# A change to a kernel

A Trainium2 kernel in raw Bass. Each change is traced through the code before it is run; then its result is given, and at the end why.

## The inputs

From the reference program:

~~~python
D_MODEL = 1024
BATCH = 1
SEQ = 512
DEPTH = 1
CTX_LEN = 256
GRID_W = 64
W_R = 1280
H_R = 5
BW = W_R // H_R
LRU_C = 8.0
CONV_R = 4
CONV_R_LEFT = 2
W_G = 1024
H_G = 8
GC = W_G // H_G
CHUNK = 128
D_FF = 2816
N_MOD = 6
EPS = 1e-6
OFF_RX = 0
OFF_RG = OFF_RX + W_R
OFF_U = OFF_RG + W_R
OFF_V = OFF_U + W_G
OFF_GR = OFF_V + W_G
OFF_GG = OFF_GR + D_MODEL
N_IN = OFF_GG + D_MODEL
_first_inputs = first_inputs
_narrow_inputs = first_inputs
CHUNK_2 = 64
SSM_WIDTH = 512
SSM_GROUP = 16
SSM_GROUPS = SSM_WIDTH // SSM_GROUP
SSM_STATE = 64
DT_MIN = 1e-3
DT_MAX = 1e-1
ATT_HEADS = 8
HEAD_DIM = 128
ATT_WIDTH = ATT_HEADS * HEAD_DIM
Q_BLOCK = 128
N_BRANCHES = 2
IN_SPLITS = (
    SSM_WIDTH,
    SSM_WIDTH + ATT_WIDTH,
    SSM_WIDTH + 2 * ATT_WIDTH,
    SSM_WIDTH + 3 * ATT_WIDTH,
    SSM_WIDTH + 3 * ATT_WIDTH + ATT_HEADS,
    SSM_WIDTH + 3 * ATT_WIDTH + ATT_HEADS + D_MODEL,
)
IN_COLS = SSM_WIDTH + 3 * ATT_WIDTH + ATT_HEADS + N_BRANCHES * D_MODEL
def setup_inputs(seed=0):
    out = dict(first_inputs(seed))
    for name, value in second_inputs(seed + 1).items():
        if name != "x":
            out[name + "_2"] = value
    return out
def setup_inputs(seed=0):
    import zlib
    import numpy as np
    out = dict(_drawn_inputs(seed))
    spreads = {}
    factors = {'mix_norm_g_2': 8.0,
     'ssm_a_re_2': 64.0,
     'ssm_a_im_2': 64.0,
     'ssm_log_step_2': 64.0,
     'ssm_b_re_2': 64.0,
     'ssm_b_im_2': 64.0,
     'ssm_c_re_2': 64.0,
     'ssm_c_im_2': 64.0,
     'fox_forget_bias_2': 4.307,
     'q_norm_g_2': 8.0,
     'k_norm_g_2': 8.0,
     'ffn_norm_g_2': 8.0,
     'peer_w_query_2': 3.311,
     'peer_sub_keys_2': 3.299,
     'peer_u_2': 3.655,
     'peer_v_2': 3.305}
    for name, (base, spread) in spreads.items():
        noise = np.random.default_rng([zlib.crc32(name.encode()), seed]).standard_normal(out[name].shape)
        drawn = base * np.exp(spread * noise) if base else spread * noise
        out[name] = __import__('jax').numpy.asarray(drawn.astype(out[name].dtype))
    for name, factor in factors.items():
        out[name] = (out[name] * factor).astype(out[name].dtype)
    return out
~~~

## The kernel

This version passes the check below. Parts that the changes do not touch are left out, as marked.

~~~python
import math
from contextlib import ExitStack
import numpy as np
import concourse.bass as bass
from concourse import mybir
F32 = mybir.dt.float32
F32R = mybir.dt.float32r
U32 = mybir.dt.uint32
ACT = mybir.ActivationFunctionType
ALU = mybir.AluOpType
AX = mybir.AxisListType.X
P = 128
T, TC = 512, 256
TX = T + TC
D = 1024
KD = D // P
# ... lines 17 to 45 left out
VECS = [("c2", 2 * KD), ("bmod", 48), ("g1", KD), ("convw", NR * KR), ("convb", NR), ("lam", 2 * NR),
        ("ba", 2 * NR), ("bx", 2 * NR), ("gv", HG), ("g2", KD), ("fcw", NF * 9), ("fcb", NF), ("gfin", KD),
        ("mixg", KD), ("are", NS), ("aim", NS), ("lstep", NS), ("dskip", KS), ("fbias", 1), ("qg", 1),
        ("kg", 1), ("ffng", KD), ("eps", 1)]
VCOL, _at = {}, 0
for _n, _w in VECS:
# ... lines 52 to 57 stand in the diff
PICKS_AT = (28, 36, 45, 54)
SPREAD_OF = [[n for n in range(T // 4) if n // SPREADS == j - SPREAD_AT] for j in range(PK)]
STAGES = []
def stage(name, signals, split=True, reader=None):
    STAGES.append((name, signals, split, reader))
for _u in range(16):
    stage(f"moda{_u}", ["T"], False)
for _u in range(NR):
    stage(f"rx{_u}", ["B", "BT"], True, lambda k, u=_u: ("pad_ready", 2 * u + k + 1))
for _n in range(2 * NR):
    stage(f"gates{_n}", ["B", "B", "B", "BT"], False, lambda k, n=_n: ("gate_tanh", 4 * n + k + 1))
    for _k in range(MODB[_n], MODB[_n + 1]):
        stage(f"modb{_k}", ["T"], False)
# ... lines 71 to 105 left out
def projection(name, bank="B"):
# ... lines 107 to 111 left out
        stage(name, [bank + "T"], True, lambda k: (sem, n + 1))
# ... lines 113 to 152 left out
TILE, BLOCK, USED, DONE, READ, FREED, HALF, WHOLE_OF, LOW = {}, {}, [], [], [], [], [], [], []
# ... lines 154 to 156 left out
    TILE[_name], BLOCK[_name], HIGH[_name] = len(USED), len(DONE), len(HIGH_DONE)
# ... lines 158 to 180 left out
def wait(eng, sem, value):
    if value > 0:
        eng.wait_ge(sem, value)
def chain(eng, sem, base=0):
    done = [0]
    def link(ins):
        done[0] += 1
        ins.then_inc(sem, 1)
        eng.wait_ge(sem, base + done[0])
        return ins
    return link
def lanes(eng, sem, count, base=0):
    done = [0]
    def link(ins):
        done[0] += 1
        ins.then_inc(sem, 1)
        wait(eng, sem, base + done[0] - count + 1)
        return ins
    return link
def build(nc, io):
    with ExitStack() as ctx:
        sems = {}
        def S(name):
            if name not in sems:
                sems[name] = ctx.enter_context(nc.semaphore(name))
            return sems[name]
        def sb(name, cols, dt=F32):
            return ctx.enter_context(nc.sbuf_tensor(name, [P, cols], dt))
# ... lines 209 to 211 left out
        ones, ident, iota, maskt = sb("ones", P), sb("ident", P), sb("iota", P), sb("mask", P)
# ... lines 213 to 215 left out
        B = 12288
        def ar(name, at, chunks, w=T, dt=F32):
            assert at + chunks * w <= ARENA
            t = nc.alloc_sbuf_tensor_at(name, [P, chunks * w], dt, offset=base + 4 * at)
            return t[:, :].rearrange("p (c w) -> p c w", w=w)
        psum = ctx.enter_context(nc.psum_tensor("psum", [P, 8, T], F32))
# ... lines 222 to 224 left out
        def V(name):
            return vec[:, VCOL[name]:VCOL[name] + dict(VECS)[name]]
# ... lines 227 to 229 left out
        def sm(w, dt=F32):
            a = small[:, taken[0]:taken[0] + w]
            taken[0] += w
            assert taken[0] <= 1024
            return a
        def t3(a, w):
            return a.rearrange("p (c w) -> p c w", w=w)
        def both(name, at, chunks, w=T):
            return ar(name + "_hi", at, chunks, w, F32R), ar(name + "_lo", at + chunks * w, chunks, w, F32R)
        mod = mod_t[:, :].rearrange("p (n k) -> p n k", k=2)
        x = ar("x", 0, KD)
        h = both("h", 4096, KD)
        xc, hc = ar("xc", B, KD, TX), both("hc", B + 6144, KD, TC)
        nrm = [[ar(f"n{j}_{k}", at + k * w, 1, w)[:, 0, :] for k in range(6)]
               for j, (at, w) in enumerate(((B + 10240, TX), (B + 23552, T), (B + 23552, T), (B + 20480, T)))]
        pads = [ar(f"pad{k}", B + 14848 + k * 784, 1, 774)[:, 0, :] for k in range(2)]
        xr = ar("xr", B + 17000, NR, TX)
        lw, la, lb = (ar(name, B + 5120 + k * 5 * TX, 5, TX) for k, name in enumerate(("lw", "la", "lb")))
        y = ar("y", B, NR)
        rr, ri, lq = ar("rr", 0, 2, TX), ar("ri", 2 * TX, 2, TX), ar("lq", B + 24680, 1, TX)[:, 0, :]
        cs, yb = ar("cs", 4 * TX, 1, TC)[:, 0, :], ar("yb", 4 * TX + TC, 1)[:, 0, :]
# ... lines 251 to 255 left out
        mg, mt, mgs = ar("mg", B, KD), ar("mt", B + 23552, 4), both("mgs", B + 5120, KD)
        ffs = both("ffs", B, NFH)
        ffp = [ar(f"ffpad{k}", B + 11264 + 672 * k, GH + 2, GW + 2) for k in range(2)]
        fcv = psum[:, 6:8, :]
# ... lines 260 to 265 stand in the diff
        qT, gaT = ar("qT", B + 4096, HEADS), ar("gaT", B + 8192, KD)
        ysh, ysl = both("ys", B + 12288, KS)
        mg2, turned = ar("mg2", B + 16384, KD), ar("turned", B + 17408, 4)
        outw, statew = ar("outw", B + 19456, 3, 2 * P), ar("statew", B + 20480, 3, SW)
        ysk, ht = ar("ysk", B + 24320, 1)[:, 0, :], ar("ht", B + 24832, 4)
        gl = ar("gl", B + 20480, 4)
        kT, vt2 = ar("kT", B, HEADS), ar("vt2", B + 12288, NB, D)
# ... lines 273 to 287 left out
        eq, prod = (ar(n, B + 16400 + k * 2048, 1, 2048)[:, 0, :] for k, n in enumerate(("eq", "prod")))
        picksT = ar("picksT", B + 20496, 3)
        hot_a, hot_b = ar("hot_a", B + 16400, 4), ar("hot_b", B + 18448, 4)
        parked = [ar(f"stage{k}", B + k * PK * TG, PK, TG) for k in range(2)]
# ... lines 292 to 298 stand in the diff
        sp2, sp4n, hba, hbx = (sm(2 * NR) for _ in range(4))
        vss, vsd, vrs = sm(NB), sm(NB), sm(NB)
        sc = [sm(NS) for _ in range(12)]
        s_step, s_mag, s_cos, s_sin = (sm(NS) for _ in range(4))
        cr, ci = sm(NS), sm(NS)
        pw = sm(10 * 2 * NS).rearrange("p (l k s) -> p l k s", k=2, s=NS)
        nmx, rs, rrs = sm(2 * NB), sm(2 * NB), sm(2 * NB)
        dcol, gsum, grec = sm(KS), sm(PH), sm(PH)
        epsc = V("eps")
        def slot(t, lo, n):
            return ring_t[:, t % R * D + lo:t % R * D + lo + n]
        def wchunk(t, k, w=P):
            return slot(t, k * w, w)
        def whl(e, k, w=P):
            at = e % RH * D + k * w
# ... lines 314 to 318 left out
        def bank(b, n=T):
# ... lines 320 to 336 left out
        def tile_used(eng, t):
            eng.wait_ge(S("pe_done"), USED[t])
# ... lines 339 to 342 left out
        def _(sp):
            def fetch(t, src, n=D):
                if t >= R:
                    name, count = FREED[t - R]
                    sp.wait_ge(S(name), count)
                sp.dma_start(slot(t, 0, n), src).then_inc(S(f"tile_loaded{t % R}"), 16)
            def stream(stage, name, n, w=D):
                for u in range(n):
# ... lines 351 to 357 stand in the diff
                for k in range(MODB[n], MODB[n + 1]):
                    fetch(TILE[f"modb{k}"], io["w_modb"][k])
            stream("rg", "w_rg", NR)
            stream("v", "w_v", 8)
            stream("u", "w_u", HG)
            fetch(TILE["mix"], io["w_sT"])
            sp.wait_ge(S("yr_ready"), NR)
            sp.dma_start(bsrow, io["bsrow"]).then_inc(S("bsrow_loaded"), 16)
            for n in range(KD):
                fetch(TILE[f"gr{n}"], io["w_gr"][n])
                fetch(TILE[f"map{2 * n}"], io["w_ssm"][2 * n][:, 0:2 * P], 2 * P)
                for k in range(2):
                    fetch(TILE[f"pr{n}"] + k, io["w_pr"][n][:, 5 * P * k:5 * P * (k + 1)], 5 * P)
                fetch(TILE[f"gg{n}"], io["w_gg"][n])
                fetch(TILE[f"map{2 * n + 1}"], io["w_ssm"][2 * n + 1][:, 0:2 * P], 2 * P)
                fetch(TILE[f"pg{n}"], io["w_pg"][n])
                if n == 1:
                    sp.wait_ge(S("yg_ready"), HG)
                    sp.dma_start(x, io["xT"]).then_inc(S("xres_loaded"), 16)
# ... lines 377 to 387 left out
            def state(c):
# ... lines 389 to 394 left out
                sp.dma_start(outw[:, c % 3, :], io["w_ssm"][c][:, 2 * P:4 * P]).then_inc(S(f"state_loaded{c % 3}"), 16)
# ... lines 396 to 401 left out
            for n, name in enumerate(BESIDE + AFTER):
                if n == 3:
                    sp.wait_ge(S("norm_done"), 3 * KD)
# ... lines 405 to 419 left out
            for k in range(2):
                sp.dma_start(keys_w[:, k, :], io["w_keys"][k]).then_inc(S("keys_loaded"), 16)
# ... lines 422 to 451 left out
            for n in range(KD):
                sp.wait_ge(S("eo_read"), n + 1)
                sp.dma_start(io["out"][n * P:(n + 1) * P, :], x[:, n, :]).then_inc(S("stored"), 16)
            sp.wait_ge(S("stored"), 16 * KD)
        @block.tensor
        def _(pe):
            PE = S("pe_done")
            def mm(out, lhsT, rhs, first, last, **kw):
                return nc.tensor.matmul(out, lhsT, rhs, start=first, stop=last, **kw)
# ... lines 461 to 482 left out
            def column_sums(k, first, banks, roots, c):
                if c == 0:
                    pe.wait_ge(S("sd_done"), roots)
                for j, bk in enumerate(banks):
                    n = first + c * len(banks) + j
                    pe.wait_ge(S("sq_ready"), n + 1)
                    mm(psum[:, bk, :], ones[:, :], nrm[k][n % 2], c == 0, c == KD - 1).then_inc(S("sq_used"), 1)
            def summed(stage, k, first, banks, roots, **kw):
                for n in range(KD + 2):
                    if n < KD:
                        ready = {**kw, "ready": kw["ready"] if n == 0 else None}
# ... lines 494 to 527 stand in the diff
                src = 2 * ((n % NR) // 2)
                for g in range(2):
                    for part, (lo, hi) in enumerate(((0, T), (T, TX))):
                        b = BLOCK[f"gates{n}"] + 2 * g + part
                        block_free(pe, b)
                        for k in range(2):
# ... lines 534 to 543 stand in the diff
                        pe.wait_ge(S(read), NB)
                    for kg in range(4):
                        e = HALF[TILE[f"{stage}{4 * half + kg}"]]
                        halves_here(pe, e)
                        for kk in range(2):
                            k = 2 * kg + kk
                            wh, wl = whl(e, kk, 512)
                            for tb in range(NB):
                                xh, xl = (a[:, k, tb * P:(tb + 1) * P] for a in h)
                                mm(psum[:, 4 + tb, :], xh, wh, k == 0, False)
                                mm(psum[:, 4 + tb, :], xh, wl, False, False)
                                last = mm(psum[:, 4 + tb, :], xl, wh, False, k == KD - 1)
# ... lines 556 to 597 left out
            def states_in(c):
                pe.wait_ge(S(f"state_loaded{c % 3}"), 32 * (c // 3 + 1))
                wait(pe, S("xs_read"), 4 * c)
# ... lines 601 to 604 left out
            def states_out(c):
                if c % 4 == 0:
                    wait(pe, S("ys_read"), c // 4)
# ... lines 608 to 612 left out
            def head_sum(n):
# ... lines 614 to 616 left out
                mm(bank(b), ones[:, :], ht[:, n % 2, :], True, True).then_inc(PE, 1)
# ... lines 618 to 654 left out
            def scores(hd):
                pe.wait_ge(S("qk_normed"), HEADS + hd + 1)
                for qb in range(NB):
# ... lines 658 to 661 left out
                    mm(bank(b)[:, qb * P:nk], ident[:, :], maskt[:, :], False, True).then_inc(PE, 1)
# ... lines 663 to 698 left out
            def turn_picks(tb):
                pe.wait_ge(S("picks_ready"), tb + 1)
                wait(pe, S("picksT_ready"), tb)
# ... lines 702 to 748 left out
        def _(act):
            A = nc.scalar.activation
            next_high = [0]
            def high(e):
                t = WHOLE_OF[e]
                tile_here(act, t)
                if e >= RH:
                    tile_used(act, WHOLE_OF[e - RH])
                A(whl(e, 0, size[t])[0], slot(t, 0, size[t]), ACT.Copy).then_inc(S("high_ready"), 1)
            def high_after(t):
                while next_high[0] < len(WHOLE_OF) and WHOLE_OF[next_high[0]] <= t + RH:
# ... lines 760 to 766 stand in the diff
            A(sp[3], sp[2], ACT.Ln).then_inc(S("sp_ln"), 1)
            A(s_step, V("lstep"), ACT.Exp).then_inc(S("s5_act"), 1)
            act.wait_ge(S("s5_dve"), 1)
            A(s_mag, sc[0], ACT.Exp).then_inc(S("s5_act"), 1)
            act.wait_ge(S("s5_dve"), 2)
            A(s_sin, sc[1], ACT.Sin).then_inc(S("s5_act"), 1)
# ... lines 773 to 788 stand in the diff
                wait(act, S("xr_ready"), n - 1)
                block_here(act, b)
                A(pad[:, 2:2 + T], bank(b), ACT.Copy).then_inc(S("pad_ready"), 1)
                block_here(act, b + 1)
                A(pad[:, T + 5:T + 5 + TC], bank(b + 1, TC), ACT.Copy).then_inc(S("pad_ready"), 1)
                high_after(TILE[f"rx{n}"])
            act.wait_ge(S("sp_done"), 1)
            act.wait_ge(S("xr_ready"), NR)
            for n in range(2 * NR):
                j = n % 5
                r_n, i_n = rr[:, n % 2, :], ri[:, n % 2, :]
                wait(act, S("lru_in"), n - 1)
                for g, (dst, bias) in enumerate(((r_n, hba), (i_n, hbx))):
                    for part, (lo, hi) in enumerate(((0, T), (T, TX))):
                        b = BLOCK[f"gates{n}"] + 2 * g + part
# ... lines 804 to 810 stand in the diff
                if n == 2 * NR - 1:
                    high_after(TILE[f"rg0"] - 1)
                if j == 4:
                    for k in range(5):
                        act.wait_ge(S("a_ready"), n - 4 + k + 1)
                        A(lw[:, k, :], lw[:, k, :], ACT.Sqrt).then_inc(S("root"), 1)
            act.wait_ge(S("lru_done"), 2 * NR)
            for n in range(NR):
                b = BLOCK[f"rg{n}"]
                block_here(act, b)
                wait(act, S("yr_ready"), n - 3)
                A(gt[:, n % 4, :], bank(b), ACT.Gelu_apprx_tanh).then_inc(S("rg_gelu"), 1)
                high_after(TILE[f"rg{n}"])
# ... lines 824 to 830 left out
            for n in range(HG):
# ... lines 832 to 837 left out
                if n < NB:
                    wait(act, S("v_sq"), n)
                    A(vjunk, vtok[:, n, :], ACT.Square, accum_out=vss[:, n:n + 1]).then_inc(S("v_sq"), 1)
                if n == NB:
                    act.wait_ge(S("v_sq"), NB)
                    A(vsd, vss, ACT.Sqrt, scale=1.0 / W_G, bias=epsc).then_inc(S("v_sd"), 1)
            high_after(TILE["mix"])
            act.wait_ge(S("yr_ready"), NR)
            def input_map(c):
# ... lines 847 to 850 left out
                A(bt[:, c % 2, :], bank(b, 2 * P), ACT.Copy).then_inc(S("bt_ready"), 1)
                act.wait_ge(S("bt_ready"), c + 1)
                act.dma_start(states_d[c][:, 2 * T:SW], bt[:, c % 2, :]).then_inc(S(f"bt_parked{c % 2}"), 16)
            for n in range(KD):
                for j, name in enumerate(("gr", "gg")):
                    b = BLOCK[f"{name}{n}"]
                    block_here(act, b)
                    wait(act, S("merged"), n - 1)
                    A(mt[:, 2 * (n % 2) + j, :], bank(b), ACT.Tanh, scale=0.5).then_inc(S(f"{name}_tanh"), 1)
# ... lines 860 to 868 left out
            def squares(k, src, first, ready):
                for c in range(KD):
                    act.wait_ge(S(ready), c + 1)
                    wait(act, S("sq_used"), first + c - 1)
                    A(nrm[k][c % 2], src[:, c, :], ACT.Square).then_inc(S("sq_ready"), 1)
            def root(k, used):
                act.wait_ge(S("sq_used"), used)
                A(nrm[k][2], psum[:, 5, :], ACT.Sqrt, scale=1.0 / D, bias=epsc).then_inc(S("sd_done"), 1)
            def highs_of_h(k, scale):
                for c in range(KD):
                    act.wait_ge(S("h_raw"), k * KD + c + 1)
                    raw = nrm[k][(4, 5, 0, 1)[c % 4]]
                    if scale is None:
                        A(h[0][:, c, :], raw, ACT.Copy).then_inc(S("h_high"), 1)
                    else:
                        A(h[0][:, c, :], raw, ACT.Copy, scale=scale[:, c:c + 1]).then_inc(S("h_high"), 1)
            for n in range(KD):
                high_after(TILE[f"out{n}"])
                act.wait_ge(S("x_mixed"), n + 1)
                wait(act, S("sq_used"), KD + n - 1)
                A(nrm[1][n % 2], x[:, n, :], ACT.Square).then_inc(S("sq_ready"), 1)
# ... lines 890 to 892 left out
            def gelu(n):
                act.wait_ge(S("ffconv"), 9 * (n + 1))
                wait(act, S("ff_used"), n - 1)
# ... lines 896 to 900 left out
            for name in FFN:
                n, t = int(name.split("_")[-1].strip("gl")), TILE[name]
                if name[0] == "g":
                    b = BLOCK[name]
                    wait(act, S("ffconv"), 9 * (n - 1))
# ... lines 906 to 913 left out
                elif name[0] == "l":
# ... lines 915 to 920 left out
                    A(ffs[0][:, n % NFH, :], fra[:, n % 2, :], ACT.Copy).then_inc(S("ff_high"), 1)
                else:
# ... lines 923 to 926 left out
                    if name[4] == "1":
                        act.wait_ge(S("x_ffn"), KD + n + 1)
                        for j in range(2):
                            k = 2 * KD + 2 * n + j
                            wait(act, S("sq_used"), k - 1)
                            A(nrm[2][k % 2], x[:, n, :], ACT.Square, scale=C("gfin", n) if j else 1.0)\
                                .then_inc(S("sq_ready"), 1)
            root(2, 4 * KD)
            act.wait_ge(S("second_sum"), 2)
            A(nrm[2][2], nrm[2][0], ACT.Sqrt, scale=1.0 / D, bias=epsc).then_inc(S("sd_done"), 1)
            park_table(3)
            highs_of_h(2, gm)
            def copy_out(name, dst, sem, n):
                b = BLOCK[f"{name}{n}"]
                block_here(act, b)
                A(dst[:, n, :], bank(b), ACT.Copy).then_inc(S(sem), 1)
# ... lines 943 to 945 left out
            def head_root(n):
                b = BLOCK[f"hs{n}"]
                block_here(act, b)
                wait(act, S("qk_normed"), n - 1)
                A(ht[:, 2 + n % 2, :], bank(b), ACT.Sqrt, scale=1.0 / P, bias=epsc).then_inc(S("hsd_done"), 1)
            def to_head(name, n, upper_bank=False):
                dst, hd = (qT, kT)[n // HEADS], n % HEADS
                if upper_bank:
                    upper_here(act, HIGH[name])
                    A(dst[:, hd, :], upper(HIGH[name]), ACT.Copy).then_inc(S(f"{name[0]}_ready"), 1)
                else:
                    block_here(act, BLOCK[name])
                    A(dst[:, hd, :], bank(BLOCK[name]), ACT.Copy).then_inc(S(f"{name[0]}_ready"), 1)
# ... lines 959 to 962 left out
                A(ht[:, n % 2, :], dst[:, hd, :], ACT.Square).then_inc(S("hsq_ready"), 1)
            def to_gate(name, upper_bank=False):
                dst, n = (mg2 if name[1] == "s" else gaT), int(name[-1])
                if upper_bank:
                    upper_here(act, HIGH[name])
                    A(dst[:, n, :], upper(HIGH[name]), ACT.Tanh, scale=0.5).then_inc(S("ga_tanh"), 1)
                else:
                    block_here(act, BLOCK[name])
                    A(dst[:, n, :], bank(BLOCK[name]), ACT.Tanh, scale=0.5).then_inc(S(f"{name[:2]}_tanh"), 1)
# ... lines 972 to 986 left out
            for name in AFTER:
                n = int(name[-1])
                if name[:3] == "glu":
                    block_here(act, BLOCK[name] + 1)
                    wait(act, S("glu_mul"), n - 1)
                    A(gl[:, n % 2, :], bank(BLOCK[name] + 1), ACT.Tanh, scale=0.5).then_inc(S("glu_tanh"), 1)
# ... lines 993 to 999 left out
            A(fl[1], fl[2], ACT.Exp, scale=-1.0).then_inc(S("f_act"), 1)
# ... lines 1001 to 1004 left out
            for half in range(2):
# ... lines 1006 to 1008 left out
                for tb in range(NB):
                    A(vt2[:, tb, half * 512:(half + 1) * 512], psum[:, 4 + tb, :], ACT.Copy).then_inc(S("v2_read"), 1)
            def exponentials(hd):
                for qb in range(NB):
# ... lines 1013 to 1016 left out
                    A(probs[qb], bank(b, (qb + 1) * P), ACT.Exp,
                      bias=nmx[:, at:at + 1], accum_out=rs[:, at:at + 1]).then_inc(S("p_exp"), 1)
            exponentials(0)
            for hd in range(HEADS):
# ... lines 1021 to 1025 left out
                if hd:
                    act.wait_ge(S("merged2"), hd)
                    A(mg2s[0][:, hd - 1, :], mg2[:, hd - 1, :], ACT.Copy).then_inc(S("mg2_high"), 1)
# ... lines 1029 to 1034 left out
                A(qT[:, hd, :], upper(b), ACT.Copy).then_inc(S("o_ready"), 1)
            act.wait_ge(S("merged2"), KD)
            A(mg2s[0][:, KD - 1, :], mg2[:, KD - 1, :], ACT.Copy).then_inc(S("mg2_high"), 1)
            for n in range(KD):
                high_after(TILE[f"out2_{n}"])
                act.wait_ge(S("x_mixed2"), n + 1)
                wait(act, S("sq_used"), 4 * KD + n - 1)
                A(nrm[3][n % 2], x[:, n, :], ACT.Square).then_inc(S("sq_ready"), 1)
# ... lines 1043 to 1046 left out
            def key_copy(n):
                b = BLOCK[f"keys{n}"] if n < KEYS_FIRST else BLOCK[f"ui{n - KEYS_FIRST}"]
                block_here(act, b)
                wait(act, S("topk_done"), n - 3)
                A(scb[:, n % 4, :], bank(b), ACT.Copy).then_inc(S("sc_ready"), 1)
# ... lines 1052 to 1065 left out
            for j in range(PK):
# ... lines 1067 to 1069 left out
                A(ga4[:, j % 4, :], psum[:, 4 + j % 2, :], ACT.Gelu_apprx_tanh).then_inc(S("ea_ready"), 1)
# ... lines 1071 to 1086 left out
        def _(ve):
            v = nc.vector
            link = chain(ve, S("dve_step"))
            TT, TS, STT = v.tensor_tensor, v.tensor_scalar, v.scalar_tensor_tensor
            next_low = [0]
            def low(e):
# ... lines 1093 to 1095 left out
                TT(wl, slot(t, 0, size[t]), wh.bitcast(F32), ALU.subtract).then_inc(S("low_by_ve"), 1)
            def low_after(t):
                while next_low[0] < HALF[TILE["ui0"]] and WHOLE_OF[next_low[0]] <= t + RH:
                    if LOW[next_low[0]][0] == "low_by_ve":
                        low(next_low[0])
                    next_low[0] += 1
# ... lines 1102 to 1104 left out
            def split(step, dst, n, src):
                hi, lo = dst[0][:, n, :], dst[1][:, n, :]
# ... lines 1107 to 1158 left out
            for k in range(8):
# ... lines 1160 to 1162 left out
                link(TT(pw[:, k + 1, 0, :], sc[8], sc[9], ALU.subtract))
                link(STT(pw[:, k + 1, 1, :], c0, 2.0, s0, ALU.mult, ALU.mult))
            def angles(batch, k, lo, hi):
                first = 4 * batch
                w, n = 2 ** k, hi - lo
                cos, sin = trig[batch % 2][:, lo:hi, 0:T], trig[batch % 2][:, lo:hi, T:2 * T]
# ... lines 1169 to 1171 left out
                pc, ps = (pw[:, k, j, first + lo:first + hi].unsqueeze(2).to_broadcast([P, n, w]) for j in range(2))
                c0, s0, c1, s1 = cos[:, :, 0:w], sin[:, :, 0:w], cos[:, :, w:2 * w], sin[:, :, w:2 * w]
                tmp = trigw[:, 0:n * w].rearrange("p (c w) -> p c w", w=w)
                link(TT(c1, c0, pc, ALU.mult))
                link(TT(tmp, s0, ps, ALU.mult))
                link(TT(c1, c1, tmp, ALU.subtract))
# ... lines 1178 to 1209 stand in the diff
                    ve.wait_ge(S("sd_done"), roots)
                    link(v.reciprocal(rstd, nrm[k][2]))
                raws = [nrm[k][j] for j in (4, 5, 0, 1)]
                def rest(c):
                    ve.wait_ge(S("h_high"), k * KD + c + 1)
                    if shift is None:
                        ins = STT(h[1][:, c, :], raws[c % 4], scale[:, c:c + 1], h[0][:, c, :].bitcast(F32),
                                  ALU.mult, ALU.subtract)
                    else:
                        ins = TT(h[1][:, c, :], raws[c % 4], h[0][:, c, :].bitcast(F32), ALU.subtract)
                    ins.then_inc(S("norm_done"), 1)
                for c in range(KD):
                    ins = TT(raws[c % 4], x[:, c, :], rstd, ALU.mult)
                    if shift is not None:
                        link(ins)
                        ins = TS(raws[c % 4], raws[c % 4], scale[:, c:c + 1], shift[:, c, 0:1], ALU.mult, ALU.add)
                    ins.then_inc(S("h_raw"), 1)
# ... lines 1227 to 1232 left out
            for n in range(NR):
# ... lines 1234 to 1237 left out
                for j, (at, lo, w) in enumerate(((0, 0, T), (T + 3, T, TC))):
                    out = xr[:, n, lo:lo + w]
                    step(TS(out, pad[:, at:at + w], tap(n, 0), C("convb", n), ALU.mult, ALU.add))
                    for k in range(1, KR):
                        ins = STT(out, pad[:, at + k:at + k + w], tap(n, k), out, ALU.mult, ALU.add)
                        if j == 1 and k == KR - 1:
                            ins.then_inc(S("xr_ready"), 1)
                        else:
                            step(ins)
            ve.wait_ge(S("norm_done"), KD)
            ve.wait_ge(S("xr_ready"), NR)
            for g in range(4):
                for j in range(5):
# ... lines 1251 to 1254 left out
                    TS(la[:, j, :], lq, -1.0, 1.0, ALU.mult, ALU.add).then_inc(S("a_ready"), 1)
                    ve.wait_ge(S("gate_tanh"), 4 * n + 4)
                    STT(lb[:, j, :], ri[:, n % 2, :], 1.0, xr[:, c, :], ALU.add, ALU.mult).then_inc(S("lru_in"), 1)
# ... lines 1258 to 1262 left out
                for j in range(5):
# ... lines 1264 to 1268 left out
                    if n < NR:
                        link(v.tensor_tensor_scan(cs, aj[:, T:TX], bj[:, T:TX], 0.0, ALU.mult, ALU.add))
                        v.tensor_tensor_scan(y[:, c, :], aj[:, 0:T], bj[:, 0:T], cs[:, TC - 1:TC], ALU.mult,
                                             ALU.add).then_inc(S("lru_done"), 1)
                    else:
                        link(v.tensor_tensor_scan(cs[:, ::-1], aj[:, T:TX][:, ::-1], bj[:, T:TX][:, ::-1], 0.0,
# ... lines 1275 to 1277 left out
                        TT(y[:, c, :], y[:, c, :], yb, ALU.add).then_inc(S("lru_done"), 1)
            ve.wait_ge(S("lru_done"), 2 * NR)
            for n in range(NR):
                step = chain(ve, S("yr_step"), n * 2)
                low_after(TILE[f"rg{n}"])
                ve.wait_ge(S("rg_gelu"), n + 1)
# ... lines 1284 to 1291 stand in the diff
            for n in range(8):
                low_after(TILE[f"v{n}"])
            for n in range(NB + 1):
                low_after(TILE[f"u{n}"])
            ve.wait_ge(S("v_sd"), 1)
            link(v.reciprocal(vrs, vsd))
            for tb in range(NB):
                TS(vtok[:, tb, :], vtok[:, tb, :], vrs[:, tb:tb + 1], None, ALU.mult).then_inc(S("v_normed"), 1)
            for n in range(NB + 1, HG):
                low_after(TILE[f"u{n}"])
            low_after(TILE["mix"])
# ... lines 1303 to 1327 left out
            def input_map(c):
# ... lines 1329 to 1333 left out
                wait(ve, S("bw_ready"), c)
                TS(bt1, bim, ci[:, c:c + 1], None, ALU.mult).then_inc(S("map_step"), 1)
                TS(bt2, bre, ci[:, c:c + 1], None, ALU.mult).then_inc(S("map_step"), 1)
# ... lines 1337 to 1339 left out
                STT(bw[:, c % 2, P:2 * P], bim, cr[:, c:c + 1], bt2, ALU.mult, ALU.add).then_inc(S("bw_ready"), 1)
# ... lines 1341 to 1360 left out
            def add_to_x(name, n, sem, scale):
                b = BLOCK[f"{name}{n}"]
                block_here(ve, b)
                STT(x[:, n, :], bank(b), scale, x[:, n, :], ALU.mult, ALU.add).then_inc(S(sem), 1)
# ... lines 1365 to 1382 left out
            for name in FFN:
                n, t = int(name.split("_")[-1].strip("gl")), TILE[name]
                low_after(t)
                if name[0] == "g":
# ... lines 1387 to 1392 left out
                    wait(ve, S("ff_gelu"), n - 1)
# ... lines 1394 to 1399 left out
                elif name[0] == "l":
# ... lines 1401 to 1405 left out
                    wait(ve, S("ff_ready"), n - 1)
# ... lines 1407 to 1423 left out
            ve.wait_ge(S("sd_done"), 3)
            link(v.reciprocal(r1, nrm[2][2]))
            TT(work, psum[:, 6, :], r1, ALU.mult).then_inc(S("second_sum"), 1)
            ve.wait_ge(S("second_sum"), 1)
            TT(work, work, r1, ALU.mult).then_inc(S("second_sum"), 1)
            ve.wait_ge(S("sd_done"), 4)
# ... lines 1430 to 1433 left out
            ve.wait_ge(S("norm_done"), 3 * KD)
            for c in range(KD):
                STT(x[:, c, :], x[:, c, :], C("gfin", c), r1, ALU.mult, ALU.mult).then_inc(S("x_normed"), 1)
# ... lines 1437 to 1439 left out
            def skip(oc):
                ve.wait_ge(S("out_done"), 4 * oc + 4)
                STT(ysk, u2[:, oc, :], C("dskip", oc), psum[:, 7, :], ALU.mult, ALU.add).then_inc(S("ys_read"), 1)
# ... lines 1443 to 1447 left out
            def head_norm(n):
# ... lines 1449 to 1452 left out
                STT(dst, dst, g, ht[:, 2 + n % 2, :], ALU.mult, ALU.mult).then_inc(S("qk_normed"), 1)
            for c in range(NS):
                cc, ss = (statew[:, c % 3, k * T:(k + 1) * T] for k in range(2))
                ve.wait_ge(S("xs_done"), c + 1)
                wait(ve, S("turned"), 4 * c)
                for k, (bk, tab) in enumerate(((5, cc), (6, ss), (6, cc), (5, ss))):
                    TT(st[:, k, :], psum[:, bk, :], tab, ALU.mult).then_inc(S("xs_read"), 1)
# ... lines 1460 to 1470 left out
                wait(ve, S("out_done"), c)
                ve.wait_ge(step, 4 * c + 3)
                TT(turned[:, 0, :], st[:, 1, :], cc, ALU.mult).then_inc(S("turned"), 1)
                STT(turned[:, 2, :], st[:, 1, :], -1.0, ss, ALU.mult, ALU.mult).then_inc(S("turned"), 1)
                ve.wait_ge(step, 4 * c + 4)
                STT(turned[:, 1, :], st[:, 3, :], -1.0, ss, ALU.mult, ALU.mult).then_inc(S("turned"), 1)
                STT(turned[:, 3, :], st[:, 3, :], -1.0, cc, ALU.mult, ALU.mult).then_inc(S("turned"), 1)
# ... lines 1478 to 1486 left out
            for name in AFTER:
# ... lines 1488 to 1493 left out
                STT(gl[:, 2 + n % 2, :], gl[:, n % 2, :], 1.0, bank(b), ALU.add, ALU.mult).then_inc(S("glu_mul"), 1)
                ve.wait_ge(S("glu_mul"), n + 1)
                ve.wait_ge(S("gs_tanh"), n + 1)
                STT(mg2[:, n, :], mg2[:, n, :], 1.0, gl[:, 2 + n % 2, :], ALU.add, ALU.mult).then_inc(S("glu_done"), 1)
# ... lines 1498 to 1503 left out
            TS(fl[0], bank(b)[0:HEADS, :], V("fbias")[0:HEADS, :], None, ALU.add).then_inc(S("f_read"), 1)
            ve.wait_ge(S("f_read"), 1)
            STT(fl[2], fl[0], -1.0, fl[0], ALU.mult, ALU.max).then_inc(S("f_abs"), 1)
            ve.wait_ge(S("f_act"), 1)
            TS(fl[3], fl[1], 1.0, None, ALU.add).then_inc(S("f_one"), 1)
# ... lines 1509 to 1527 left out
            def shares(hd):
                at = NB * (hd % 2)
                for qb in range(NB):
                    ve.wait_ge(S("p_exp"), NB * hd + qb + 1)
                    link(v.reciprocal(rrs[:, at + qb:at + qb + 1], rs[:, at + qb:at + qb + 1]))
                    TS(probs[qb], probs[qb], rrs[:, at + qb:at + qb + 1], None, ALU.mult).then_inc(S("p_ready"), 1)
# ... lines 1534 to 1537 left out
            def merge2(hd):
# ... lines 1539 to 1541 left out
                STT(mg2[:, hd, :], mg2[:, hd, :], 0.5, gaT[:, hd, :], ALU.mult, ALU.add).then_inc(S("merged2"), 1)
# ... lines 1543 to 1595 left out
            for tb in range(NB):
                for h0 in range(0, PH, 4):
                    for j in range(4):
                        s0 = tops[:, tb, 2 * (h0 + j) * TOPK:(2 * (h0 + j) + 1) * TOPK]
                        s1 = tops[:, tb, (2 * (h0 + j) + 1) * TOPK:(2 * (h0 + j) + 2) * TOPK]
                        TT(t3(cand[:, j, :], TOPK), s0.unsqueeze(2).to_broadcast([P, TOPK, TOPK]),
                           s1.unsqueeze(1).to_broadcast([P, TOPK, TOPK]), ALU.add).then_inc(S("cand_ready"), 1)
# ... lines 1603 to 1625 left out
                TT(t3(picks[:, tb, 2 * P:3 * P], TOPK), t3(bexp, TOPK),
                   grec.unsqueeze(2).to_broadcast([P, PH, TOPK]), ALU.mult).then_inc(S("picks_ready"), 1)
# ... lines 1628 to 1701 left out
def _two_pi_parts():
    out, rest = [], TWO_PI
    for bits in (9, 11):
        scale = 2.0 ** (bits - math.ceil(math.log2(rest)))
# ... lines 1706 to 1716 left out
def kernel(**inputs):
# ... lines 1718 to 1728 left out
    put("w_moda", _tiles(wm[:, :2048]))
# ... lines 1730 to 1739 left out
    both = np.stack([wa, wx], axis=0).reshape(2, 2, 5, 2, P, 2, P)
# ... lines 1741 to 1791 left out
    io = {k: nc.dram_tensor(k, w.shape, F32, kind="ExternalInput").ap() for k, w in arrays.items()}
    io["out"] = nc.dram_tensor("out", (D, T), F32, kind="ExternalOutput").ap()
# ... lines 1794 to 1796 left out
~~~

## The check

Each version is built for the chip and then run in the instruction-level simulator with its race detector on. The run must end, and the outputs must be finite and agree with the reference within bounds. A version can fail by a data race, a semaphore race, a deadlock, NaN or inf, wrong values, a read of memory that it has not written, or a refusal by the build. The simulator fills memory that was never written with NaN and refuses most reads of bytes that still belong to an earlier tile.

## Change 1, to the kernel above

~~~diff
--- before.py
+++ after.py
@@ -52,6 +52,7 @@
     VCOL[_n] = _at
     _at += _w
 NVEC = _at
+MA, MB = 64, 64
 MODB = [32 * n // (2 * NR) for n in range(2 * NR + 1)]
 KEYS_FIRST = 4
 SPREAD_AT, SPREADS = 56, 3
@@ -260,6 +261,7 @@
         fge, fra = (ar(n, B + 12608 + k * 1024, 2) for k, n in enumerate(("fge", "fra")))
         trig = [ar(f"trig{k}", B + 14656 + k * 4096, 4, 2 * T) for k in range(2)]
         trigw = ar("trigw", B + 22848, 1, 704)[:, 0, :]
+        modb = psum[:, 4:8, :].rearrange("p b (n r) -> p (b n) r", r=MB)
         bw, bt = ar("bw", B + 25600, 2, 2 * P), ar("bt", B + 26112, 2, 2 * P)
         bt1, bt2 = (ar(f"bt{k}", B + 26624 + P * k, 1, P)[:, 0, :] for k in range(2))
         u2, st = ar("u2", B, KS), ar("st", B + 2048, 4)
@@ -292,7 +294,7 @@
         ga4 = ar("ga4", B + 24080, 4)
         abuf, gbuf = ar("abuf", B, NV), ar("gbuf", B + NV * T, NV)
         ews, er = both("ews", B + 8192, NV), ar("er", B + 14336, 2)
-        silu = t3(sm(2 * KD), 2)
+        silu = ar("silu", B + 26000, KD, 2 * MA)
         a1, a2, gm = t3(sm(2 * KD), 2), sm(KD), sm(KD)
         hm2 = sm(KD)
         sp = [sm(2 * NR) for _ in range(6)]
@@ -351,7 +353,8 @@
                     fetch(TILE[f"{stage}{u}"], io[name][u], w)
             sp.dma_start(vec[:, :], io["vecs"]).then_inc(S("vecs_loaded"), 16)
             sp.dma_start(xc, io["xc"]).then_inc(S("x_loaded"), 16)
-            stream("moda", "w_moda", 16)
+            for u in range(16):
+                fetch(TILE[f"moda{u}"], io["w_moda"][u // 2 + 8 * (u % 2)])
             stream("rx", "w_rx", NR)
             for n in range(2 * NR):
                 fetch(TILE[f"gates{n}"], io["w_gates"][n], 4 * P)
@@ -494,34 +497,39 @@
                         project(f"{stage}{n}", ready.pop("act"), **ready)
                     if n >= 2:
                         column_sums(k, first, banks, roots, n - 2)
-            def modulation(name, n):
+            def modulation(name, out, w):
                 t = TILE[name]
                 tile_here(pe, t)
                 for k in range(KD):
-                    last = mm(psum[:, 4, 2 * n:2 * n + 2], wchunk(t, k), silu[:, k, :], k == 0, k == KD - 1)
+                    last = mm(out, wchunk(t, k), silu[:, k, 0:w], k == 0, k == KD - 1)
                 last.then_inc(PE, 1)
+            def later_modulation(n):
+                modulation(f"modb{n}", psum[:, 4 + n * MB // T, n * MB % T:n * MB % T + MB], MB)
             pe.wait_ge(S("consts_ready"), 4)
             for c in range(KD):
                 pe.wait_ge(S("sq_ready"), c + 1)
-                sq = nrm[0][c % 2]
-                mm(psum[:, 6, 0:TC], ones[:, :], sq[:, T:TX], c == 0, c == KD - 1)
-                mm(psum[:, 5, :], ones[:, :], sq[:, 0:T], c == 0, c == KD - 1).then_inc(S("sq_used"), 1)
-            pe.wait_ge(S("silu_ready"), 1)
+                sq = nrm[0][(0, 1, 4, 5)[c % 4]]
+                mm(psum[:, 0, :], ones[:, :], sq[:, 0:T], c == 0, c == KD - 1)
+                mm(psum[:, 1, 0:TC], ones[:, :], sq[:, T:TX], c == 0, c == KD - 1).then_inc(S("sq_used"), 1)
+            pe.wait_ge(S("silu_ready"), KD)
             for u in range(16):
-                modulation(f"moda{u}", u)
-            pe.wait_ge(S("norm_done"), KD)
+                if u % 2 == 0:
+                    wait(pe, S("mod_read"), u // 2 - 3)
+                modulation(f"moda{u}", psum[:, 4 + u // 2 % 4, u % 2 * 2 * MA:(u % 2 + 1) * 2 * MA], 2 * MA)
             for u in range(NR):
                 b, e = BLOCK[f"rx{u}"], HALF[TILE[f"rx{u}"]]
                 halves_here(pe, e)
                 block_free(pe, b)
                 block_free(pe, b + 1)
                 for k in range(KD):
+                    if u == 0:
+                        pe.wait_ge(S("norm_done"), k + 1)
                     last0 = three(bank(b), whl(e, k), h, k, k == 0, k == KD - 1)
                     last1 = three(bank(b + 1, TC), whl(e, k), hc, k, k == 0, k == KD - 1)
                 last0.then_inc(PE, 1)
                 last1.then_inc(PE, 1)
             pe.wait_ge(S("xr_ready"), NR)
-            pe.wait_ge(S("mod_read"), 1)
+            pe.wait_ge(S("mod_read"), KD)
             for n in range(2 * NR):
                 t = TILE[f"gates{n}"]
                 tile_here(pe, t)
@@ -534,10 +542,10 @@
                             last = mm(bank(b, hi - lo), wchunk(t, 2 * g + k), xr[:, src + k, lo:hi], k == 0, k == 1)
                         last.then_inc(PE, 1)
                 for k in range(MODB[n], MODB[n + 1]):
-                    modulation(f"modb{k}", 16 + k)
+                    later_modulation(k)
             for u in range(NR):
                 project(f"rg{u}", h)
-            pe.wait_ge(S("mod_read"), 2)
+            pe.wait_ge(S("mod_read"), KD + 1)
             def token_major(stage, read):
                 for half in range(2):
                     if half:
@@ -760,7 +768,9 @@
                     high(next_high[0])
                     next_high[0] += 1
             act.wait_ge(S("vecs_loaded"), 16)
-            A(silu, t3(V("c2"), 2), ACT.Silu).then_inc(S("silu_ready"), 1)
+            for c in range(KD):
+                A(silu[:, c, :].rearrange("p (k r) -> p k r", k=2),
+                  t3(V("c2"), 2)[:, c, :].unsqueeze(2).to_broadcast([P, 2, MA]), ACT.Silu).then_inc(S("silu_ready"), 1)
             act.wait_ge(S("sp_abs"), 1)
             A(sp[1], sp[0], ACT.Exp, scale=-1.0).then_inc(S("sp_exp"), 1)
             act.wait_ge(S("sp_one"), 1)
@@ -773,16 +783,17 @@
             A(s_cos, sc[2], ACT.Sin).then_inc(S("s5_act"), 1)
             act.wait_ge(S("x_loaded"), 16)
             for c in range(KD):
-                wait(act, S("sq_used"), c - 1)
-                A(nrm[0][c % 2], xc[:, c, :], ACT.Square).then_inc(S("sq_ready"), 1)
+                wait(act, S("sq_used"), c - 3)
+                A(nrm[0][(0, 1, 4, 5)[c % 4]], xc[:, c, :], ACT.Square).then_inc(S("sq_ready"), 1)
             act.wait_ge(S("sq_used"), KD)
-            A(nrm[0][2][:, T:TX], psum[:, 6, 0:TC], ACT.Sqrt, scale=1.0 / D, bias=epsc)
-            A(nrm[0][2][:, 0:T], psum[:, 5, :], ACT.Sqrt, scale=1.0 / D, bias=epsc).then_inc(S("sd_done"), 1)
-            high_after(TILE["moda15"])
+            A(nrm[0][2][:, 0:T], psum[:, 0, :], ACT.Sqrt, scale=1.0 / D, bias=epsc).then_inc(S("sd_done"), 1)
+            A(nrm[0][2][:, T:TX], psum[:, 1, 0:TC], ACT.Sqrt, scale=1.0 / D, bias=epsc).then_inc(S("ctx_sd_done"), 1)
             for c in range(KD):
                 act.wait_ge(S("h_raw"), c + 1)
-                A(h[0][:, c, :], xc[:, c, 0:T], ACT.Copy)
-                A(hc[0][:, c, :], xc[:, c, T:TX], ACT.Copy).then_inc(S("h_high"), 1)
+                A(h[0][:, c, :], xc[:, c, 0:T], ACT.Identity, bias=mod[:, c, 0:1])
+                A(hc[0][:, c, :], xc[:, c, T:TX], ACT.Identity, bias=mod[:, c, 1:2]).then_inc(S("h_high"), 1)
+                if c == KD - 2:
+                    high_after(TILE["moda15"])
             act.wait_ge(S("pads_zero"), 2)
             for n in range(NR):
                 b, pad = BLOCK[f"rx{n}"], pads[n % 2]
@@ -804,7 +815,7 @@
                         block_here(act, b)
                         A(dst[:, lo:hi], bank(b, hi - lo), ACT.Tanh, scale=0.5, bias=bias[:, n:n + 1])\
                             .then_inc(S("gate_tanh"), 1)
-                wait(act, S("lru_done"), 5 * (n // 5))
+                wait(act, S("lru_done"), n - 4)
                 act.wait_ge(S("gate_tanh"), 4 * n + 2)
                 A(lw[:, j, :], r_n, ACT.Tanh, scale=sp2[:, n:n + 1], bias=sp2[:, n:n + 1]).then_inc(S("decay"), 1)
                 A(la[:, j, :], r_n, ACT.Exp, scale=sp4n[:, n:n + 1], bias=sp4n[:, n:n + 1]).then_inc(S("decay"), 1)
@@ -1178,32 +1189,31 @@
                 link(TT(s1, s0, pc, ALU.mult))
                 link(TT(tmp, c0, ps, ALU.mult))
                 link(TT(s1, s1, tmp, ALU.add))
-            ve.wait_ge(S("sd_done"), 1)
-            link(v.reciprocal(nrm[0][3], nrm[0][2]))
-            for c in range(KD):
-                TT(xc[:, c, :], xc[:, c, :], nrm[0][3], ALU.mult).then_inc(S("xc_divided"), 1)
-            low_after(TILE["moda15"])
-            ve.wait_ge(S("xc_divided"), KD)
             bm = V("bmod").unsqueeze(2).to_broadcast([P, 48, 2])
-            pm = psum[:, 4, 0:96].rearrange("p (n k) -> p n k", k=2)
-            tile_used(ve, TILE["moda15"])
-            TT(mod[:, 0:16, :], pm[:, 0:16, :], bm[:, 0:16, :], ALU.add).then_inc(S("mod_read"), 1)
-            ve.wait_ge(S("mod_read"), 1)
-            for k in range(2):
-                link(STT(a1[:, :, k], mod[:, 8:16, k], 1.0, V("g1"), ALU.add, ALU.mult))
+            rstd_x = nrm[0][3]
             def lows_of_xc(c):
                 ve.wait_ge(S("h_high"), c + 1)
-                TT(h[1][:, c, :], xc[:, c, 0:T], h[0][:, c, :].bitcast(F32), ALU.subtract)
-                TT(hc[1][:, c, :], xc[:, c, T:TX], hc[0][:, c, :].bitcast(F32), ALU.subtract)\
-                    .then_inc(S("norm_done"), 1)
+                STT(h[1][:, c, :], xc[:, c, 0:T], mod[:, c, 0:1], h[0][:, c, :].bitcast(F32), ALU.add, ALU.subtract)
+                STT(hc[1][:, c, :], xc[:, c, T:TX], mod[:, c, 1:2], hc[0][:, c, :].bitcast(F32), ALU.add,
+                    ALU.subtract).then_inc(S("norm_done"), 1)
+            ve.wait_ge(S("sd_done"), 1)
+            link(v.reciprocal(rstd_x[:, 0:T], nrm[0][2][:, 0:T]))
+            ve.wait_ge(S("ctx_sd_done"), 1)
+            link(v.reciprocal(rstd_x[:, T:TX], nrm[0][2][:, T:TX]))
             for c in range(KD):
+                tile_used(ve, TILE[f"moda{2 * c + 1}"])
+                pair = psum[:, 4 + c % 4, 0:4 * MA].rearrange("p (n k r) -> p n k r", k=2, r=MA)
+                TT(mod[:, c:c + 9:8, :], pair[:, :, :, 0], bm[:, c:c + 9:8, :], ALU.add).then_inc(S("mod_read"), 1)
+                ve.wait_ge(S("mod_read"), c + 1)
+                link(TS(a1[:, c, :], mod[:, 8 + c, :], 1.0, V("g1")[:, c:c + 1], ALU.add, ALU.mult))
                 for k, (lo, hi) in enumerate(((0, T), (T, TX))):
-                    ins = TS(xc[:, c, lo:hi], xc[:, c, lo:hi], a1[:, c, k:k + 1], mod[:, c, k:k + 1],
-                             ALU.mult, ALU.add)
+                    ins = STT(xc[:, c, lo:hi], xc[:, c, lo:hi], a1[:, c, k:k + 1], rstd_x[:, lo:hi], ALU.mult,
+                              ALU.mult)
                 ins.then_inc(S("h_raw"), 1)
                 if c:
                     lows_of_xc(c - 1)
             lows_of_xc(KD - 1)
+            low_after(TILE["moda15"])
             def norm(k, roots, scale, shift, rstd=None):
                 if rstd is None:
                     rstd = nrm[k][3]
@@ -1284,8 +1294,8 @@
                 step(TT(y[:, n, :], y[:, n, :], gt[:, n % 4, :], ALU.mult))
                 split(step, yr, n, y[:, n, :]).then_inc(S("yr_ready"), 1)
             tile_used(ve, TILE["modb31"])
-            TT(mod[:, 16:48, :], pm[:, 16:48, :], bm[:, 16:48, :], ALU.add).then_inc(S("mod_read"), 1)
-            ve.wait_ge(S("mod_read"), 2)
+            TT(mod[:, 16:48, 0:1], modb[:, :, 0:1], bm[:, 16:48, 0:1], ALU.add).then_inc(S("mod_read"), 1)
+            ve.wait_ge(S("mod_read"), KD + 1)
             link(TS(hm2, mod[:, 16:24, 0], 0.5, None, ALU.mult))
             link(STT(a2, mod[:, 32:40, 0], 1.0, V("g2"), ALU.add, ALU.mult))
             link(TT(gm, V("gfin"), V("mixg"), ALU.mult))
~~~

### Trace

1. The hunks, in order.
- `MA, MB = 64, 64`, two widths.
- `modb`: a view of PSUM banks 4 to 7 as 32 groups of 64 columns.
- `silu`: moves from `sm` to the arena, B+26000 to B+27024, eight chunks of 128.
- SP: `moda{u}` loads tile `u // 2 + 8 * (u % 2)`.
- PE: `modulation` takes an output and a width. The norm sums go to banks 0 and 1 with four square buffers. Pairs go to bank `4 + u//2%4`. `rx0` waits on `norm_done` per k, and `mod_read` waits become KD and KD+1.
- ACT: eight Silu writes; square wait `c - 3`; roots split into `sd_done` and `ctx_sd_done`; Identity with bias; `high_after` moved; `lru_done` wait `n - 4`.
- DVE: first norm rewritten pair by pair, `low_after` moved, late read of `modb`.

2. Does the tile order match the columns? u=0,1 load tiles 0 and 8; u=6,7 load 3 and 11; u=14,15 load 7 and 15. Ring indices still ascend with u. Pair c fills columns 0:128 and 128:256 of its bank, and the view `(n k r)` with k=2, r=64 gives n=0 for tile c and n=1 for tile 8+c. `mod[:, c:c+9:8, :]` names c and c+8; for c=7, 7 and 15. The `bm` slice has the same [P,2,2] shape.

3. Does `silu` hold the right copies? `[:, c, :]` as (k r) takes the two `c2` values, each 64 times. The first 64 columns are k=0 and the next 64 k=1. `later_modulation` reads 0:64, so only k=0, and the late add writes `mod[:, 16:48, 0:1]`. Printed later readers (`hm2`, `a2`) use index 0, and `shift[:, c, 0:1]` does too. Column 1 above 16 has no printed reader.

4. Who else touches B+26000..27024 while it lives? Its last reader is `modb31` in gate 19. `lq` ends at B+25448 and `xr` at B+24680. `bt` (from 26112), `bt1` and `bt2` (to 26880) overlap, and `bw` (25600..26112) overlaps by 112 columns; they belong to `input_map`, which on ACT comes after `act.wait_ge(S("yr_ready"), NR)`. `yr` needs `rg_gelu`, which needs PE's `rg`, issued after `modb31`; MATMULs complete in program order. The hidden `gt` is written after an `rg` block, so it is behind too. ARENA is not printed; `bt2` shows at least B+26880, and `silu` needs 144 more columns. That stays open.

5. Could the new squares buffers collide? `nrm[0][4]` and `[5]` cover B+13312 to B+14848; `pads` begin exactly at 14848, and `hc` ends at 10240. `trig` starts at 14656 and so overlaps `[5]` by 192 columns. `trig` also covers `pads` and `xr`, and its tables are parked on ACT in the FFN and after it, so it belongs to that phase; its first call is left out. Buffer reuse: c=4 rewrites buffer 0 after `sq_used` 1, and c=7 rewrites buffer 5 after 4, which is PE's c=3. PE indexes by the same tuple.

6. Banks 0 and 1. Each c issues bank 0 then bank 1, and the latter increments. ACT reads after `sq_used` 8. Is `rx0`, reusing low banks, held back? PE's first `rx0` matmul follows `norm_done` 1, which DVE gives after `sd_done` and `ctx_sd_done`; both root reads are therefore complete. Blocks after it come later on PE.

7. Banks 4 to 7 with pairs. The wait `u // 2 - 3` at u=8 is `mod_read` 1, so pair 0 was read before bank 4 is rewritten; at u=14 it is 4, pair 3, bank 7. While DVE reads pair c, PE is at most three banks ahead. DVE waits on `moda{2c+1}`, the second half. The odd group's `start` clears bits in its bank, not data, as the Trainium skill's PSUM page says, and the even group is complete.

8. The late modulation: group n goes to bank 4 + n*64//512, column n*64%512: n=0 bank 4 column 0, n=17 bank 6 column 64, n=31 bank 7 column 448. It starts after `mod_read` KD. `modb[:, :, 0:1]` steps 64 evenly through the four banks. PE does not enter `token_major` until KD+1, which this read gives. `rg` runs meanwhile in banks by `bank(b)`, whose body is left out; the old code kept bank 4 live through these same blocks, but 5 to 7 are not proved by that.

9. DVE arithmetic. `a1` is (mod+1)*g1, one immediate and one [P,1] scalar. The STT gives xc*a1*rstd; ACT adds the shift as bias while rounding into `h[0]`; the low part is (xc + shift) - h[0]. That equals the old value up to rounding. Each add has one PSUM input at most. `rstd_x` comes through `link`, `mod` through `mod_read`, `a1` through `link`. Each STT's xc is read again on DVE only after `h_high`, itself behind `h_raw`. DVE writes columns c+1 and c+9 of `mod` while ACT reads column c: disjoint.

10. Do two instructions with one increment leave a gap? `h_raw` and `norm_done` ride on the second of two DVE instructions, `h_high` on the second of two ACTIVATEs. The Trainium skill's tensor engine page calls ACT and DVE queues strict FIFO; the pair runs on one pipeline, so the later completion covers the earlier.

11. Deadlock from the moved `high_after`? ACT enters it at c=6, with `h_high` already 7. DVE at c=7 needs `moda15`, and PE needs `mod_read` 4 for it: available. DVE's `lows_of_xc(6)` needs `h_high` 7: met. Tiles of `rx` load once PE frees `moda` slots, which needs nothing from ACT's pending highs. Then ACT gives `h_high` 8, DVE finishes and does `low_after`; PE's `halves_here` opens, with `norm_done` already 8. No cycle.

12. `lru_done` at `n - 4`: slot j was last used by n-5, whose end makes the count n-4. For n=5 the wait is 1, for n=9 it is 5, for n=19 it is 15. The increment rides on the last scan, or on the final add after linked scans, so `aj` and `bj` are consumed. Group g's roots are all issued at j=4, before the next group's waits. Lines 1258 to 1268 are not all printed; the printed order fits.

13. `xc_divided` is gone, and its only printed waiter went with it. `sd_done` still gains one here, so later counts 3 and 4 hold. Hidden users cannot be checked.

14. No fault stands in the printed lines. The riskiest new access is PE rewriting banks 4 to 7 pair by pair, closed by `wait(pe, S("mod_read"), u // 2 - 3)`. The remaining doubt is ARENA's size and hidden waits. A pass is expected.

Verdict before the run: it passes the check (chance of passing: 82 in 100).

### Result

The version passed the check.

## Why change 1 passed

A near version failed with a data race:

~~~text
PsumBankConflict: PSUM bank conflict (core 0): DVE READ(psum) and the earlier PE WRITE(psum) both use PSUM bank 4, partitions 0-31, and nothing orders them: the earlier instruction is PE instruction #48 and engine DVE is only synchronized with PE instructions through #32.
Prior Instruction I-2282 :  PE Matmult out=[dt.float32@psum_set+2432:[[4096, 128], [1, 128]]] in=[dt.float32@silu_179_set+896:[[1024, 128], [1, 128]], dt.float32@ring_set+3968:[[5120, 128], [1, 128]]] start_tensor_calc=False stop_tensor_calc=True tile_size=(128, 128) tile_position=(0, 0)  update:S[pe_done]++1
[cut]
~~~

From that version to this one:

~~~diff
--- before.py
+++ after.py
@@ -262,5 +262,4 @@
         trig = [ar(f"trig{k}", B + 14656 + k * 4096, 4, 2 * T) for k in range(2)]
         trigw = ar("trigw", B + 22848, 1, 704)[:, 0, :]
-        moda = psum[:, 4:8, :].rearrange("p b (n r) -> p (b n) r", r=MA)
         modb = psum[:, 4:8, :].rearrange("p b (n r) -> p (b n) r", r=MB)
         bw, bt = ar("bw", B + 25600, 2, 2 * P), ar("bt", B + 26112, 2, 2 * P)
@@ -515,5 +514,7 @@
             pe.wait_ge(S("silu_ready"), KD)
             for u in range(16):
-                modulation(f"moda{u}", psum[:, 4 + u // 4, u % 4 * 2 * MA:(u % 4 + 1) * 2 * MA], 2 * MA)
+                if u % 2 == 0:
+                    wait(pe, S("mod_read"), u // 2 - 3)
+                modulation(f"moda{u}", psum[:, 4 + u // 2 % 4, u % 2 * 2 * MA:(u % 2 + 1) * 2 * MA], 2 * MA)
             for u in range(NR):
                 b, e = BLOCK[f"rx{u}"], HALF[TILE[f"rx{u}"]]
@@ -1202,6 +1203,6 @@
             for c in range(KD):
                 tile_used(ve, TILE[f"moda{2 * c + 1}"])
-                pair = moda[:, 4 * c:4 * c + 4, 0].rearrange("p (n k) -> p n k", k=2)
-                TT(mod[:, c:c + 9:8, :], pair, bm[:, c:c + 9:8, :], ALU.add).then_inc(S("mod_read"), 1)
+                pair = psum[:, 4 + c % 4, 0:4 * MA].rearrange("p (n k r) -> p n k r", k=2, r=MA)
+                TT(mod[:, c:c + 9:8, :], pair[:, :, :, 0], bm[:, c:c + 9:8, :], ALU.add).then_inc(S("mod_read"), 1)
                 ve.wait_ge(S("mod_read"), c + 1)
                 link(TS(a1[:, c, :], mod[:, 8 + c, :], 1.0, V("g1")[:, c:c + 1], ALU.add, ALU.mult))
~~~

The riskiest place is DVE reading pair c of the modulation results while PE goes on writing later pairs. In the near version tile `u` went to bank `4 + u // 4`, so pairs 0 and 1 shared bank 4. DVE waited only for `moda1` before reading pair 0, and nothing held PE back.

The message fits this. With 16 sum matmuls and 8 per tile, #32 is the end of `moda1` and #48 the end of `moda3`. Offset 2432 is 4*512 + 3*128, bank 4 in the fourth group, and ring offset 3968 is 3*1024 + 896, the last chunk of the fourth tile.

Here pair c has bank `4 + u // 2 % 4` to itself until pair c+4. `wait(pe, S("mod_read"), u // 2 - 3)` holds `moda8` until `mod_read` is 1, when pair 0 has been read, and `moda14` until it is 4. DVE's `tile_used` on `moda{2c+1}` orders the read after both halves.

The deciding rule comes from the PSUM skill page and the message: two engines' accesses to one bank and quadrant must be ordered, even at different columns.

The trace in hindsight. The forecast was right, and step 7 decided it: values 1 at `moda8` and 4 at `moda14` recount correctly, and PE is at most three pairs ahead.

Step 5 is false in "`trig` also covers `pads` and `xr`": `trig` ends at B+22848, while `xr` runs from B+17000 to B+24680, so 1832 columns lie outside it.

Steps 4, 5, 8, 12 and 13 rest partly on left-out lines: ARENA's size, the first `trig` call, `bank`, parts of the scan loop and hidden waiters. The pass settles these doubts for the check: `silu` fits, no late block conflicts in banks 4 to 7, and no missing waiter stops the run. It settles nothing about the chip.

To carry over. When a reader on another engine starts consuming PSUM results piece by piece while TensorE still produces, check that the piece being read and the pieces being written never share a bank and quadrant, and that a wait guards each return to one.
